# Slot count of the general SBUF tile pool used by the MLP phase

A Trainium2 kernel in Tile, reviewed for correctness before it was run.

## The reference

~~~python
import jax
import jax.numpy as jnp
from jax import lax
import numpy as np
D_MODEL = 2048
BATCH = 1
SEQ = 256
DEPTH = 1
A_HEADS = 8
A_HEAD_DIM = 128
A_WIDTH = A_HEADS * A_HEAD_DIM
MOBA_BLOCK = 256
MOBA_TOPK = 3
MOBA_Q_CHUNK = 16
ROPE_THETA = 500000.0
ROPE_DIM = A_HEAD_DIM // 4
R_HEADS = 8
R_KEY_DIM = 128
R_VAL_DIM = 128
R_KWIDTH = R_HEADS * R_KEY_DIM
R_VWIDTH = R_HEADS * R_VAL_DIM
R_CHUNK = 64
N_BRANCH = 2
D_FF = 4 * D_MODEL
D_IN = 3 * A_WIDTH + 2 * R_KWIDTH + 2 * R_VWIDTH + N_BRANCH * D_MODEL
EPS = 1e-6
kernel_name = "hybrid_moba_hgrn2_gated_merge_block"
def _rmsnorm(x, g):
    x32 = x.astype(jnp.float32)
    y = x32 * lax.rsqrt(jnp.mean(x32 * x32, axis=-1, keepdims=True) + EPS)
    return y.astype(x.dtype) * g
def _rope_tables(seq, dtype):
    pos = jnp.arange(seq, dtype=jnp.float32)
    inv_freq = ROPE_THETA ** (-jnp.arange(0, ROPE_DIM, 2, dtype=jnp.float32) / ROPE_DIM)
    ang = pos[:, None] * inv_freq[None, :]
    return jnp.cos(ang).astype(dtype), jnp.sin(ang).astype(dtype)
def _partial_rope(x, cos, sin):
    half = ROPE_DIM // 2
    x1 = x[..., :half]
    x2 = x[..., half:ROPE_DIM]
    return jnp.concatenate([x1 * cos - x2 * sin, x2 * cos + x1 * sin, x[..., ROPE_DIM:]], axis=-1)
def _moba_attention(q, k, v):
    bsz, nh, seq, hd = q.shape
    s_pad = -(-seq // MOBA_BLOCK) * MOBA_BLOCK
    pad = ((0, 0), (0, 0), (0, s_pad - seq), (0, 0))
    q = jnp.pad(q, pad)
    k = jnp.pad(k, pad)
    v = jnp.pad(v, pad)
    nb = s_pad // MOBA_BLOCK
    kb = k.reshape(bsz, nh, nb, MOBA_BLOCK, hd)
    vb = v.reshape(bsz, nh, nb, MOBA_BLOCK, hd)
    k_mean = jnp.mean(kb.astype(jnp.float32), axis=3)
    gate = jnp.einsum('bhsd,bhnd->bhsn', q.astype(jnp.float32), k_mean)
    q_pos = jnp.arange(s_pad)
    q_blk = q_pos // MOBA_BLOCK
    past = jnp.arange(nb)[None, :] < q_blk[:, None]
    gate = jnp.where(past, gate, -jnp.inf)
    n_top = min(MOBA_TOPK, nb)
    _, top_idx = lax.top_k(gate, n_top)
    top_valid = top_idx < q_blk[:, None]
    own = jnp.broadcast_to(q_blk[:, None], (bsz, nh, s_pad, 1)).astype(top_idx.dtype)
    idx = jnp.concatenate([top_idx, own], axis=-1)
    valid = jnp.concatenate([top_valid, jnp.ones((bsz, nh, s_pad, 1), dtype=bool)], axis=-1)
    n_sel = n_top + 1
    n_chunks = s_pad // MOBA_Q_CHUNK
    def to_chunks(t):
        return jnp.moveaxis(t.reshape(bsz, nh, n_chunks, MOBA_Q_CHUNK, *t.shape[3:]), 2, 0)
    b_ix = jnp.arange(bsz)[:, None, None, None]
    h_ix = jnp.arange(nh)[None, :, None, None]
    offs = jnp.arange(MOBA_BLOCK)
    scale = hd ** -0.5
    def attend(args):
        q_c, idx_c, valid_c, pos_c = args
        k_sel = kb[b_ix, h_ix, idx_c]
        v_sel = vb[b_ix, h_ix, idx_c]
        key_pos = idx_c[..., None] * MOBA_BLOCK + offs
        mask = valid_c[..., None] & (key_pos <= pos_c[None, None, :, None, None])
        logits = jnp.einsum('bhqd,bhqnld->bhqnl', q_c, k_sel, preferred_element_type=jnp.float32) * scale
        logits = jnp.where(mask, logits, -jnp.inf).reshape(bsz, nh, MOBA_Q_CHUNK, n_sel * MOBA_BLOCK)
        p = jax.nn.softmax(logits, axis=-1).reshape(bsz, nh, MOBA_Q_CHUNK, n_sel, MOBA_BLOCK)
        return jnp.einsum('bhqnl,bhqnld->bhqd', p.astype(v_sel.dtype), v_sel)
    out = lax.map(attend, (to_chunks(q), to_chunks(idx), to_chunks(valid), q_pos.reshape(n_chunks, MOBA_Q_CHUNK)))
    out = jnp.moveaxis(out, 0, 2).reshape(bsz, nh, s_pad, hd)
    return out[:, :, :seq]
def _hgrn2(q, f_pre, i, lb):
    bsz, seq, _ = q.shape
    n_chunks = seq // R_CHUNK
    def to_chunks(t, d):
        return t.astype(jnp.float32).reshape(bsz, n_chunks, R_CHUNK, R_HEADS, d).transpose(1, 0, 3, 2, 4)
    qc = to_chunks(jax.nn.silu(q.astype(jnp.float32)), R_KEY_DIM)
    lb_h = lb.reshape(R_HEADS, R_KEY_DIM)[None, None, :, None, :]
    f = lb_h + (1.0 - lb_h) * jax.nn.sigmoid(to_chunks(f_pre, R_KEY_DIM))
    log_f = jnp.log(f)
    kc = 1.0 - f
    vc = to_chunks(i, R_VAL_DIM)
    causal = jnp.tril(jnp.ones((R_CHUNK, R_CHUNK), dtype=bool))[:, :, None]
    def step(state, inp):
        q_t, k_t, v_t, lf_t = inp
        b = jnp.cumsum(lf_t, axis=2)
        diff = b[:, :, :, None, :] - b[:, :, None, :, :]
        decay = jnp.exp(jnp.where(causal, diff, -jnp.inf))
        scores = jnp.einsum('bhtsd,bhsd->bhts', q_t[:, :, :, None, :] * decay, k_t)
        o = jnp.einsum('bhts,bhsv->bhtv', scores, v_t) + jnp.einsum('bhtd,bhdv->bhtv', q_t * jnp.exp(b), state)
        b_last = b[:, :, -1:, :]
        state = jnp.exp(b_last[:, :, 0, :])[..., None] * state + jnp.einsum('bhsd,bhsv->bhdv', k_t * jnp.exp(b_last - b), v_t)
        return state, o
    state0 = jnp.zeros((bsz, R_HEADS, R_KEY_DIM, R_VAL_DIM), jnp.float32)
    _, o = lax.scan(step, state0, (qc, kc, vc, log_f))
    return o.transpose(1, 0, 3, 2, 4).reshape(bsz, seq, R_HEADS, R_VAL_DIM)
def _layer(x, w_in, b_gate, attn_norm_g, q_norm_g, k_norm_g, lb, hgrn_out_norm_g, w_up_a, w_up_r, w_out, mlp_norm_g, w_mlp1, w_mlp2):
    bsz, seq, _ = x.shape
    h = _rmsnorm(x, attn_norm_g)
    proj = h @ w_in
    sizes = [A_WIDTH] * 3 + [R_KWIDTH] * 2 + [R_VWIDTH] * 2 + [D_MODEL] * N_BRANCH
    q_a, k_a, v_a, q_r, f_r, i_r, g_r, gate_a, gate_r = jnp.split(proj, np.cumsum(sizes)[:-1].tolist(), axis=-1)
    def heads(t):
        return t.reshape(bsz, seq, A_HEADS, A_HEAD_DIM)
    cos, sin = _rope_tables(seq, x.dtype)
    q_a = _partial_rope(_rmsnorm(heads(q_a), q_norm_g).transpose(0, 2, 1, 3), cos, sin)
    k_a = _partial_rope(_rmsnorm(heads(k_a), k_norm_g).transpose(0, 2, 1, 3), cos, sin)
    v_a = heads(v_a).transpose(0, 2, 1, 3)
    o_a = _moba_attention(q_a, k_a, v_a).transpose(0, 2, 1, 3).reshape(bsz, seq, A_WIDTH)
    o_r = _hgrn2(q_r, f_r, i_r, lb)
    g_r = jax.nn.sigmoid(g_r.astype(jnp.float32).reshape(bsz, seq, R_HEADS, R_VAL_DIM))
    o_r = (_rmsnorm(o_r, hgrn_out_norm_g.astype(jnp.float32)) * g_r).reshape(bsz, seq, R_VWIDTH).astype(x.dtype)
    merged = jax.nn.sigmoid(gate_a + b_gate[0]) * (o_a @ w_up_a) + jax.nn.sigmoid(gate_r + b_gate[1]) * (o_r @ w_up_r)
    x = x + merged @ w_out
    u = jax.nn.relu(_rmsnorm(x, mlp_norm_g) @ w_mlp1)
    return x + (u * u) @ w_mlp2
def setup_inputs(seed: int = 0) -> dict:
    key = jax.random.key(seed)
    ks = jax.random.split(key, 16)
    f32 = jnp.float32
    def nrm(k, shape, fan_in):
        return jax.random.normal(k, shape, f32) * (fan_in ** -0.5)
    def gain(k, shape):
        return 1.0 + 0.02 * jax.random.normal(k, shape, f32)
    return {
        "x": jax.random.normal(ks[0], (BATCH, SEQ, D_MODEL), f32),
        "w_in": nrm(ks[1], (DEPTH, D_MODEL, D_IN), D_MODEL),
        "b_gate": 0.02 * jax.random.normal(ks[2], (DEPTH, N_BRANCH, D_MODEL), f32),
        "attn_norm_g": gain(ks[3], (DEPTH, D_MODEL)),
        "q_norm_g": gain(ks[4], (DEPTH, A_HEAD_DIM)),
        "k_norm_g": gain(ks[5], (DEPTH, A_HEAD_DIM)),
        "hgrn_lb_logits": 0.5 * jax.random.normal(ks[6], (DEPTH + 1, R_KWIDTH), f32),
        "hgrn_out_norm_g": gain(ks[7], (DEPTH, R_VAL_DIM)),
        "w_up_a": nrm(ks[8], (DEPTH, A_WIDTH, D_MODEL), A_WIDTH),
        "w_up_r": nrm(ks[9], (DEPTH, R_VWIDTH, D_MODEL), R_VWIDTH),
        "w_out": nrm(ks[10], (DEPTH, D_MODEL, D_MODEL), D_MODEL),
        "mlp_norm_g": gain(ks[11], (DEPTH, D_MODEL)),
        "w_mlp1": nrm(ks[12], (DEPTH, D_MODEL, D_FF), D_MODEL),
        "w_mlp2": nrm(ks[13], (DEPTH, D_FF, D_MODEL), D_FF),
    }
def reference(x, w_in, b_gate, attn_norm_g, q_norm_g, k_norm_g, hgrn_lb_logits, hgrn_out_norm_g, w_up_a, w_up_r, w_out, mlp_norm_g, w_mlp1, w_mlp2):
    lb_all = jnp.cumsum(jax.nn.softmax(hgrn_lb_logits.astype(jnp.float32), axis=0), axis=0)
    for l in range(DEPTH):
        x = _layer(x, w_in[l], b_gate[l], attn_norm_g[l], q_norm_g[l], k_norm_g[l], lb_all[l], hgrn_out_norm_g[l], w_up_a[l], w_up_r[l], w_out[l], mlp_norm_g[l], w_mlp1[l], w_mlp2[l])
    return x
_drawn_inputs = setup_inputs
def setup_inputs(seed=0):
    import zlib
    import numpy as np
    out = dict(_drawn_inputs(seed))
    spreads = {}
    factors = {'b_gate': 8.0,
     'attn_norm_g': 7.369,
     'q_norm_g': 8.0,
     'k_norm_g': 8.0,
     'hgrn_lb_logits': 2.976,
     'hgrn_out_norm_g': 31.956,
     'mlp_norm_g': 9.127}
    for name, (base, spread) in spreads.items():
        noise = np.random.default_rng([zlib.crc32(name.encode()), seed]).standard_normal(out[name].shape)
        drawn = base * np.exp(spread * noise) if base else spread * noise
        out[name] = jnp.asarray(drawn.astype(out[name].dtype))
    for name, factor in factors.items():
        out[name] = (out[name] * factor).astype(out[name].dtype)
    return out
~~~

## The kernel before

This version passed the check below.

~~~python
from contextlib import ExitStack
import numpy as np
import concourse.bass as bass
import concourse.tile as tile
from concourse import mybir
from concourse._compat import with_exitstack
F32 = mybir.dt.float32
F32R = mybir.dt.float32r
I32 = mybir.dt.int32
AF = mybir.ActivationFunctionType
OP = mybir.AluOpType
AX = mybir.AxisListType
P = 128
T = 256
D = 2048
KD = D // P
NH = 8
FF = 8192
EPS = 1e-6
NEG = -1e30
UW = 2048
LEVELS = 8
WARM = 11
@with_exitstack
def layer_kernel(ctx: ExitStack, tc: tile.TileContext, xT, vecs, wv, wm, wg, wu, wo, w1, w2, cf, cm, out):
    nc = tc.nc
    cp = ctx.enter_context(tc.tile_pool(name="const", bufs=1))
    wp = ctx.enter_context(tc.tile_pool(name="weights", bufs=3))
    dp = ctx.enter_context(tc.tile_pool(name="spill", bufs=1, space=bass.MemoryType.DRAM))
    catp = ctx.enter_context(tc.tile_pool(name="cat", bufs=1))
    pm = ctx.enter_context(tc.tile_pool(name="pmain", bufs=4, space=bass.MemoryType.PSUM))
    pp = ctx.enter_context(tc.tile_pool(name="pside", bufs=4, space=bass.MemoryType.PSUM))
    early = ExitStack()
    pool = {
        "g": early.enter_context(tc.tile_pool(name="gen", bufs=20)),
        "s": early.enter_context(tc.tile_pool(name="small", bufs=3)),
    }
    cnt = [0]
    def uid(s):
        cnt[0] += 1
        return f"{s}_{cnt[0]}"
    def g4(s, shape=(P, 1024), dt=F32):
        return pool["g"].tile(list(shape), dt, tag="g", name=uid(s))
    def s1(s, dt=F32, n=256):
        return pool["s"].tile([P, n], dt, tag=f"s{n}", name=uid(s), bufs=6 if n == 256 else 3)
    def bank(s, where=pp):
        return where.tile([P, 512], F32, tag="b", name=uid(s))
    units = []
    for u in range(16):
        units.append(wv[u])
    for u in (*range(24, 40), *range(24)):
        units.append(wm[u])
    for u in range(16):
        units.append(wg[u])
    for u in range(16):
        units += [wm[40 + u], wu[u]]
    for u in range(16):
        units.append(wo[u])
    MLP = len(units)
    def rows(k, b):
        half, s, q = k // 8, k // 4 % 2, k % 4
        at = 32 * half + 8 * b
        w = w2[at : at + 8].rearrange("(u s) p f -> s p u f", s=2)[s]
        return w[:, :, q * 512 : (q + 1) * 512]
    split = {}
    raws = {}
    def pieces(u):
        n = 4 if u < 2 else 2 if u < 6 else 1
        w = UW // n
        return [slice(i * w, (i + 1) * w) for i in range(n)]
    def load(u):
        if u >= len(units) or u in raws:
            return
        raws[u] = wp.tile([P, UW], F32, tag="raw", name=f"raw{u}")
        for s in pieces(u):
            if u < 4:
                load_x(u, s)
            nc.sync.dma_start(raws[u][:, s], units[u][:, s])
    xr = []
    def load_x(c, s):
        if s.start == 0:
            xr.append(g4("xr", (P, 4, T)))
        if s.start % 1024 == 0:
            k = slice(s.start // 512, s.start // 512 + 2)
            nc.sync.dma_start(xr[c][:, k, :], xT[c][:, k, :])
    def two_parts(u):
        return [wp.tile([P, UW], F32R, tag=n, name=f"{n}{u}") for n in ("hi", "lo")]
    def cut(u):
        if u >= len(units):
            return
        raw = raws.pop(u)
        hi, lo = two_parts(u)
        for s in pieces(u):
            if u < 4:
                parts_of_x(range(4 * u + s.start // 512, 4 * u + s.stop // 512))
            nc.scalar.activation(hi[:, s], raw[:, s], AF.Copy)
            nc.vector.tensor_sub(lo[:, s], raw[:, s], hi[:, s].bitcast(F32))
        split[u] = (hi, lo)
    AHEAD = 2
    done = [0]
    later = []
    def ahead(u):
        if u < MLP:
            load(u)
            cut(u)
        elif u - MLP < len(later):
            split[u] = later[u - MLP][0]()
    def unit(look=True):
        u = done[0]
        done[0] += 1
        if look:
            ahead(u + AHEAD)
        return split.pop(u)
    side = []
    budget = [0.0]
    def step(allow=2.8):
        budget[0] = min(allow, budget[0] + allow)
        for s in list(side[:2]):
            if budget[0] <= 0:
                break
            c = next(s, None)
            if c is None:
                side.remove(s)
            else:
                budget[0] -= c
    def drain():
        while side:
            for s in list(side):
                if next(s, None) is None:
                    side.remove(s)
    NV = 16 + 16 + 32 + 3 + 16
    vt = cp.tile([P, NV], F32, name="vt")
    nc.scalar.dma_start(vt, vecs)
    warm = pool["g"].tile([P, 512], F32R, tag="g", name="warm")
    nc.vector.memset(warm.bitcast(F32), 0.0)
    pwarm = bank("pwarm")
    for i in range(WARM):
        nc.tensor.matmul(pwarm, warm[:, :P], warm, start=True, stop=True)
    first = cp.tile([P, 1], F32, name="first")
    nc.scalar.activation(first, warm[:, :1].bitcast(F32), AF.Copy)
    for u in range(3):
        load(u)
    ident = cp.tile([P, P], F32, name="ident")
    ahead_consts = pool["s"].tile([P, 768], F32, name="consts", bufs=1)
    cmask = ahead_consts[:, :256]
    rope = ahead_consts[:32, 256:768]
    eye32 = cp.tile([P, 32], I32, name="eye32")
    left = cp.tile([P, 5, 16], I32, name="left")
    def load_consts():
        nc.sync.dma_start(ident, cf[:, :128])
        nc.sync.dma_start(cmask, cf[:, 128:384])
        nc.sync.dma_start(rope, cf[:32, 384:896])
        for b in range(4):
            r = slice(32 * b, 32 * b + 32)
            nc.sync.dma_start(eye32[r], cm[r, 32 * b : 32 * b + 32])
            m = cm[r, 128:].rearrange("p (v c) -> p v c", v=5)
            nc.sync.dma_start(left[r], m[:, :, 16 * b : 16 * b + 16])
    g_in = vt[:, 0:16]
    g_mlp = vt[:, 16:32]
    b_gate = vt[:, 32:64].rearrange("p (a k) -> p a k", a=2)
    g_q, g_k, g_o = (vt[:, 64 + i : 65 + i] for i in range(3))
    lbl = vt[:, 67:83].rearrange("p (a h) -> p a h", a=2)
    ones_r = cp.tile([P, P], F32R, name="ones_r")
    nc.vector.memset(ones_r.bitcast(F32), 1.0)
    ones = cp.tile([P, P], F32, name="ones")
    nc.vector.memset(ones, 1.0)
    eps_t = cp.tile([P, 1], F32, name="eps_t")
    nc.vector.memset(eps_t, EPS)
    lsc_t = cp.tile([P, 1], F32, name="lsc_t")
    nc.vector.memset(lsc_t, float(-0.5 * np.log(128.0)))
    xcat = catp.tile([P, KD, 512], F32R, tag="cat", name="xcat")
    def parts_of_x(ks):
        for k in ks:
            src = xr[k // 4][:, k % 4, :]
            nc.scalar.activation(xcat[:, k, :T], src, AF.Copy, scale=g_in[:, k : k + 1])
            nc.vector.scalar_tensor_tensor(
                xcat[:, k, T:], src, g_in[:, k : k + 1], xcat[:, k, :T].bitcast(F32), op0=OP.mult, op1=OP.subtract
            )
    for u in range(2):
        cut(u)
    def rms_rows(ps, dst, n):
        nc.scalar.activation(dst, ps, AF.Sqrt, scale=1.0 / n, bias=eps_t)
        nc.vector.reciprocal(dst, dst)
    rstd = cp.tile([P, T], F32, name="rstd")
    rcol = cp.tile([P, 2], F32, name="rcol")
    lb = cp.tile([P, 2, NH], F32, name="lb")
    def prepare():
        acc = g4("acc", (P, 4, T))
        for c in range(4):
            if c == 0:
                nc.scalar.activation(acc, xr[0], AF.Square)
            else:
                sq = g4("xsq", (P, 4, T))
                nc.scalar.activation(sq, xr[c], AF.Square)
                nc.vector.tensor_add(acc, acc, sq)
            if c % 2:
                yield 1.2 * c
        ssum = s1("ssum")
        nc.vector.tensor_reduce(ssum, acc.rearrange("p k t -> p t k"), axis=AX.X, op=OP.add)
        yield 1.2
        ps = bank("ps_ss")
        for t in range(2):
            nc.tensor.matmul(ps[:, t : t + 1], ssum[:, t * P : (t + 1) * P], ones[:, :1], start=True, stop=True)
        rms_rows(ps[:, :2], rcol, D)
        ps = bank("ps_ss")
        nc.tensor.matmul(ps[:, :T], ones, ssum, start=True, stop=True)
        rms_rows(ps[:, :T], rstd, D)
        yield 2.2
        lbm = cp.tile([P, NH], F32, name="lbm")
        lbe = cp.tile([P, 2, NH], F32, name="lbe")
        nc.vector.tensor_max(lbm, lbl[:, 0, :], lbl[:, 1, :])
        for i in range(2):
            nc.vector.tensor_sub(lbe[:, i, :], lbl[:, i, :], lbm)
        nc.scalar.activation(lbe, lbe, AF.Exp)
        nc.vector.tensor_add(lbm, lbe[:, 0, :], lbe[:, 1, :])
        nc.vector.reciprocal(lbm, lbm)
        nc.vector.tensor_mul(lb[:, 0, :], lbe[:, 0, :], lbm)
        nc.vector.tensor_scalar(lb[:, 1, :], lb[:, 0, :], -1.0, 1.0, op0=OP.mult, op1=OP.add)
        yield 1.0
    vv, ii = [[g4(n, (P, 1024)) for _ in range(2)] for n in ("v", "i")]
    def leave(c, pst):
        for t in range(2):
            dst = (vv if c < 2 else ii)[t][:, (c % 2) * 512 : (c % 2 + 1) * 512]
            nc.scalar.activation(dst, pst[t], AF.Copy, scale=rcol[:, t : t + 1])
    full = []
    for c in range(4):
        pst = [bank(f"pv{t}", pm) for t in range(2)]
        for q in range(4):
            hi, lo = unit()
            hi, lo = (x.rearrange("p (k f) -> p k f", k=4) for x in (hi, lo))
            for k in range(4):
                kk = 4 * q + k
                for t in range(2):
                    xh = xcat[:, kk, t * P : (t + 1) * P]
                    xl = xcat[:, kk, T + t * P : T + (t + 1) * P]
                    nc.tensor.matmul(pst[t], xh, hi[:, k, :], start=(kk == 0), stop=False)
                    nc.tensor.matmul(pst[t], xh, lo[:, k, :], start=False, stop=False)
                    nc.tensor.matmul(pst[t], xl, hi[:, k, :], start=False, stop=(kk == KD - 1))
            if c == 0 and q == 3:
                load_consts()
                side.append(prepare())
            step(3.6)
            if q == 3 and full:
                leave(*full.pop())
        full.append((c, pst))
    leave(*full.pop())
    def ws(parts, pst=None):
        pst = pst if pst is not None else bank("pw", pm)
        n = len(parts)
        for i, (h, l, cat) in enumerate(parts):
            nc.tensor.matmul(pst, h, cat, start=(i == 0), stop=False)
        for i, (h, l, cat) in enumerate(parts):
            nc.tensor.matmul(pst[:, T:], l, cat[:, :T], start=False, stop=(i == n - 1))
        return pst
    def ws_group(*tiles):
        ps = [bank("pw", pm) for _ in tiles]
        for pst, parts in zip(ps, tiles):
            for i, (h, l, cat) in enumerate(parts):
                nc.tensor.matmul(pst, h, cat, start=(i == 0), stop=False)
        for pst, parts in zip(ps, tiles):
            for i, (h, l, cat) in enumerate(parts):
                nc.tensor.matmul(pst[:, T:], l, cat[:, :T], start=False, stop=(i == len(parts) - 1))
        return ps
    def unit_parts(hi, lo, cats, off=0):
        return [
            (hi[:, off + k * P : off + (k + 1) * P], lo[:, off + k * P : off + (k + 1) * P], c)
            for k, c in enumerate(cats)
        ]
    def summed(pst, dst):
        c = s1("cross")
        nc.scalar.activation(c, pst[:, T:], AF.Copy)
        nc.vector.tensor_add(dst, pst[:, :T], c)
    xcats = [xcat[:, k, :] for k in range(KD)]
    def scaled(dst, pst):
        s = s1("s")
        summed(pst, s)
        nc.vector.tensor_mul(dst, s, rstd)
    def project(*dsts):
        parts = [unit_parts(*unit(), xcats) for _ in dsts]
        for dst, pst in zip(dsts, ws_group(*parts)):
            scaled(dst, pst)
    def to_parts(dst, src, lo_engine=None):
        nc.scalar.activation(dst[0], src, AF.Copy)
        nc.vector.tensor_sub(dst[1], src, dst[0].bitcast(F32))
    orc = [None] * NH
    oac = [None] * NH
    ro = [None] * 2
    qs, fs, kss, qps, sds = [], [], [], [], []
    def enter(g, q, f):
        sg = g4("rsg", (P, 4, T))
        nc.scalar.activation(sg, q, AF.Sigmoid)
        nc.scalar.activation(f, f, AF.Sigmoid)
        nc.vector.tensor_mul(q, q, sg)
        yield 1.2
        for h in range(4):
            hh = 4 * g + h
            nc.vector.tensor_scalar(
                f[:, h, :], f[:, h, :], lb[:, 1, hh : hh + 1], lb[:, 0, hh : hh + 1], op0=OP.mult, op1=OP.add
            )
        ks = g4("rks", (P, 4, T))
        nc.vector.tensor_scalar(ks, f, -1.0, 1.0, op0=OP.mult, op1=OP.add)
        sd = g4("rsd", (P, 8, P))
        nc.gpsimd.memset(sd, 0.0)
        yield 2.1
        qp = g4("rqp", (P, 4, T))
        nc.vector.tensor_mul(qp, q, f)
        for kept, new in ((qs, q), (fs, f), (kss, ks), (qps, qp), (sds, sd)):
            kept.append(new)
        yield 1.2
    def recur():
        while len(sds) < 2:
            yield 0.0
        sxs = []
        near = g4("near", (P, 16, 32))
        nc.gpsimd.memset(near, 0.0)
        cols = [(g, h, t) for g in range(2) for h in range(4) for t in range(2)]
        pd = bank("pd")
        for i, (g, h, t) in enumerate(cols):
            for b in range(4):
                c = slice(t * P + 32 * b, t * P + 32 * b + 32)
                nc.tensor.matmul(
                    pd[32 * b : 32 * b + 32, i * 32 : (i + 1) * 32],
                    kss[g][:, h, c], qs[g][:, h, c], start=True, stop=True,
                )
        nc.vector.copy_predicated(
            near,
            eye32[:, None, :].to_broadcast([P, 16, 32]),
            pd.rearrange("p (i t) -> p i t", i=16),
        )
        yield 0.7
        for lv in range(LEVELS):
            h2 = 1 << lv
            nb = P // (2 * h2)
            if lv < 5:
                pd = bank("pd")
                for i, (g, h, t) in enumerate(cols):
                    for b in range(4):
                        c = slice(t * P + 32 * b, t * P + 32 * b + 32)
                        rhs = qps[g][:, h, c].rearrange("p (n a j) -> p n a j", a=2, j=h2)[:, :, 1, :]
                        dst = pd[32 * b : 32 * b + 32, i * 16 : (i + 1) * 16]
                        nc.tensor.matmul(
                            dst.rearrange("p (n j) -> p n j", j=h2), kss[g][:, h, c], rhs, start=True, stop=True
                        )
                mk = left[:, lv, :].rearrange("p (n j) -> p n j", j=h2)
                dst = near.rearrange("p i (n a j) -> p i n a j", a=2, j=h2)[:, :, :, 1, :]
                nc.vector.copy_predicated(
                    dst,
                    mk[:, None, :, :].to_broadcast([P, 16, 16 // h2, h2]),
                    pd[:, :256].rearrange("p (i n j) -> p i n j", i=16, j=h2),
                )
                if lv == 4:
                    for g in range(2):
                        for b in range(4):
                            r = slice(32 * b, 32 * b + 32)
                            nc.scalar.activation(sds[g][r, :, r], near[r, 8 * g : 8 * g + 8], AF.Copy)
            elif lv < 7:
                pds = [bank("pd")] if lv == 5 else [bank("pd") for _ in range(2)]
                per = 16 // len(pds)
                for i, (g, h, t) in enumerate(cols):
                    pd, at_i = pds[i // per], i % per
                    for n in range(nb):
                        at = n * 2 * h2
                        c = t * P + at
                        nc.tensor.matmul(
                            pd[at : at + h2, at_i * h2 : (at_i + 1) * h2],
                            kss[g][:, h, c : c + h2], qps[g][:, h, c + h2 : c + 2 * h2], start=True, stop=True,
                        )
                for g in range(2):
                    pd, off = (pds[0], 8 * g * h2) if lv == 5 else (pds[g], 0)
                    for n in range(nb):
                        at = n * 2 * h2
                        nc.scalar.activation(
                            sds[g][at : at + h2, :, at + h2 : at + 2 * h2],
                            pd[at : at + h2, off : off + 8 * h2].rearrange("p (i j) -> p i j", i=8), AF.Copy,
                        )
            else:
                for g in range(2):
                    pd = bank("pd")
                    for h in range(4):
                        nc.tensor.matmul(
                            pd[:, h * P : (h + 1) * P], kss[g][:, h, :P], qps[g][:, h, P:], start=True, stop=True
                        )
                    sx = g4("rsx", (P, 4, P))
                    nc.scalar.activation(sx, pd.rearrange("p (h t) -> p h t", h=4), AF.Copy)
                    sxs.append(sx)
                yield 0.1
                break
            kv, qv = ([x.rearrange("p h (n a j) -> p (h n) a j", a=2, j=h2) for x in xs] for xs in (kss, qps))
            tv = [f.rearrange("p h (n a j) -> p (h n) a j", a=2, j=h2)[:, :, :, 0] for f in fs]
            n = tv[0].shape[1]
            for g in range(2):
                nc.vector.tensor_mul(kv[g][:, :, 0, :], kv[g][:, :, 0, :], tv[g][:, :, 1:2].to_broadcast([P, n, h2]))
            for g in range(2):
                nc.vector.tensor_mul(qv[g][:, :, 1, :], qv[g][:, :, 1, :], tv[g][:, :, 0:1].to_broadcast([P, n, h2]))
            for g in range(2):
                nc.vector.tensor_mul(tv[g][:, :, 0], tv[g][:, :, 0], tv[g][:, :, 1])
            yield 4.0
        for g in range(2):
            o = g4("ro", (P, 4, T))
            for b in range(2):
                po = bank("po")
                for j in range(2):
                    h = 2 * b + j
                    hc = slice((4 * g + h) * P, (4 * g + h + 1) * P)
                    nc.tensor.matmul(po[:, j * T : j * T + P], ii[0][:, hc], sds[g][:, 2 * h, :], start=True, stop=True)
                    nc.tensor.matmul(
                        po[:, j * T + P : (j + 1) * T], ii[0][:, hc], sxs[g][:, h, :], start=True, stop=False
                    )
                    nc.tensor.matmul(
                        po[:, j * T + P : (j + 1) * T], ii[1][:, hc], sds[g][:, 2 * h + 1, :], start=False, stop=True
                    )
                nc.scalar.activation(o[:, 2 * b : 2 * b + 2, :], po.rearrange("p (h t) -> p h t", h=2), AF.Copy)
            ro[g] = o
    def head_rms(x, log_scale=0.0):
        sq = g4("sq", (P, 4, T))
        nc.scalar.activation(sq, x, AF.Square)
        yield 0.1
        sh = g4("sqh", (P, 4, T), F32R)
        nc.scalar.activation(sh, sq, AF.Copy)
        sl = g4("sql", (P, 4, T), F32R)
        nc.vector.tensor_sub(sl, sq, sh.bitcast(F32))
        yield 1.2
        for b in range(2):
            pb = bank("pb")
            hs = slice(2 * b, 2 * b + 2)
            nc.tensor.matmul(pb, ones_r, sh[:, hs, :], start=True, stop=False)
            nc.tensor.matmul(pb, ones_r, sl[:, hs, :], start=False, stop=True)
            nc.scalar.activation(
                sq[:, hs, :], pb.rearrange("p (h t) -> p h t", h=2), AF.Ln, scale=1.0 / P, bias=eps_t
            )
        nc.scalar.activation(sq, sq, AF.Exp, scale=-0.5, bias=log_scale)
        yield 0.1
        return sq
    def recur_out(g, sg):
        while ro[g] is None:
            yield 0.0
        o = ro[g]
        rs = yield from head_rms(o)
        nc.vector.scalar_tensor_tensor(o, o, g_o, rs, op0=OP.mult, op1=OP.mult)
        nc.vector.tensor_mul(o, o, sg)
        yield 2.3
        for b in range(2):
            oc = g4("orc", (P, 2, 512), F32R)
            to_parts((oc[:, :, :T], oc[:, :, T:]), o[:, 2 * b : 2 * b + 2, :])
            for j in range(2):
                orc[4 * g + 2 * b + j] = oc[:, j, :]
        yield 1.2
    shuf = [(i + 16) % 32 for i in range(32)]
    def rotate(x):
        r = pool["g"].tile([32, 4, T], F32, tag="g", name=uid("rot"))
        nc.vector.stream_shuffle(r, x[:32], shuf)
        nc.vector.tensor_mul(x[:32], x[:32], rope[:, None, :T].to_broadcast([32, 4, T]))
        yield 2.3
        nc.vector.tensor_mul(r, r, rope[:, None, T:].to_broadcast([32, 4, T]))
        nc.vector.tensor_add(x[:32], x[:32], r)
        yield 2.3
    def attend(g, q, k):
        rq = yield from head_rms(q, lsc_t)
        nc.vector.scalar_tensor_tensor(q, q, g_q, rq, op0=OP.mult, op1=OP.mult)
        yield 1.2
        yield from rotate(q)
        rk = yield from head_rms(k)
        nc.vector.scalar_tensor_tensor(k, k, g_k, rk, op0=OP.mult, op1=OP.mult)
        yield 1.2
        yield from rotate(k)
        nmx = pool["s"].tile([P, 8], F32, tag="c8", name=uid("nmx"), bufs=8)
        sm = pool["s"].tile([P, 8], F32, tag="c8", name=uid("sm"), bufs=8)
        pt = []
        l0 = g4("l0", (P, 4, P))
        l1 = g4("l1", (P, 4, T))
        for t, l in ((0, l0), (1, l1)):
            w = (t + 1) * P
            mk = cmask[:, T - w :]
            per = 512 // w
            for b in range(4 // per):
                pl = bank("pl")
                for j in range(per):
                    h = b * per + j
                    nc.tensor.matmul(
                        pl[:, j * w : (j + 1) * w], q[:, h, t * P : (t + 1) * P], k[:, h, :w], start=True, stop=True
                    )
                nc.vector.tensor_add(
                    l[:, b * per : (b + 1) * per, :],
                    pl.rearrange("p (h s) -> p h s", h=per),
                    mk[:, None, :].to_broadcast([P, per, w]),
                )
            c = slice(4 * t, 4 * t + 4)
            nc.vector.tensor_reduce(nmx[:, c], l, axis=AX.X, op=OP.max, negate=True)
            for h in range(4):
                i = 4 * t + h
                nc.scalar.activation(
                    l[:, h, :], l[:, h, :], AF.Exp, bias=nmx[:, i : i + 1], accum_out=sm[:, i : i + 1]
                )
            yield 1.5 * (t + 1)
            nc.vector.reciprocal(sm[:, c], sm[:, c])
            nc.vector.tensor_mul(l, l, sm[:, c][:, :, None].to_broadcast([P, 4, w]))
            yield 0.6 * (t + 1) + 0.2
            for s in range(t + 1):
                ptr = bank("ptr")
                for h in range(4):
                    nc.tensor.transpose(ptr[:, h * P : (h + 1) * P], l[:, h, s * P : (s + 1) * P], ident)
                d = g4("pt", (P, 4, P))
                nc.scalar.activation(d, ptr.rearrange("p (h t) -> p h t", h=4), AF.Copy)
                pt.append(d)
            yield 0.1
        for b in range(2):
            po = bank("po")
            for j in range(2):
                h = 2 * b + j
                hc = slice((4 * g + h) * P, (4 * g + h + 1) * P)
                nc.tensor.matmul(po[:, j * T : j * T + P], vv[0][:, hc], pt[0][:, h, :], start=True, stop=True)
                nc.tensor.matmul(po[:, j * T + P : (j + 1) * T], vv[0][:, hc], pt[1][:, h, :], start=True, stop=False)
                nc.tensor.matmul(po[:, j * T + P : (j + 1) * T], vv[1][:, hc], pt[2][:, h, :], start=False, stop=True)
            oc = g4("oac", (P, 2, 512), F32R)
            to_parts((oc[:, :, :T], oc[:, :, T:]), po.rearrange("p (h t) -> p h t", h=2))
            for j in range(2):
                oac[4 * g + 2 * b + j] = oc[:, j, :]
        yield 1.2
    def heads(*dsts):
        for d in dsts:
            for h in range(0, 4, 2):
                project(d[:, h, :], d[:, h + 1, :])
                step()
                step()
    for g in range(2):
        q = g4("aq", (P, 4, T))
        k = g4("ak", (P, 4, T))
        heads(q, k)
        side.append(attend(g, q, k))
    for g in range(2):
        q = g4("rq", (P, 4, T))
        f = g4("rf", (P, 4, T))
        heads(q, f)
        side.append(enter(g, q, f))
    side.append(recur())
    for g in range(2):
        sg = g4("sgr", (P, 4, T))
        heads(sg)
        nc.scalar.activation(sg, sg, AF.Sigmoid)
        side.append(recur_out(g, sg))
    ga = []
    for j in range(0, KD, 2):
        if j % 4 == 0:
            gt = g4("ga", (P, 4, T))
        two = [gt[:, j % 4 + i, :] for i in range(2)]
        project(*two)
        ga += two
        step()
        step()
    drain()
    mcat = []
    for j in range(KD):
        gr = s1("gr")
        gate = unit_parts(*unit(), xcats)
        hi, lo = unit()
        pg, pr, pa = ws_group(gate, unit_parts(hi, lo, orc, 1024), unit_parts(hi, lo, oac, 0))
        scaled(gr, pg)
        sig = nc.scalar.activation(gr, gr, AF.Sigmoid, bias=b_gate[:, 1, j : j + 1])
        with tc.issue_after(sig.ins):
            nc.scalar.activation(ga[j], ga[j], AF.Sigmoid, bias=b_gate[:, 0, j : j + 1])
        r = s1("r")
        summed(pr, r)
        nc.vector.tensor_mul(r, r, gr)
        a = s1("a")
        summed(pa, a)
        nc.vector.tensor_mul(a, a, ga[j])
        nc.vector.tensor_add(a, a, r)
        if j % 2 == 0:
            mt = g4("mcat", (P, 2, 512), F32R)
        to_parts((mt[:, j % 2, :T], mt[:, j % 2, T:]), a)
        mcat.append(mt[:, j % 2, :])
    x2cats = []
    EIGHTHS = 8
    ucat = {}
    usum = {}
    upart = {}
    fast = []
    slow = [[bank(f"py{b}{t}") for t in range(2)] for b in range(2)]
    def raw_of(name, src):
        if name[0] == "w":
            r = wp.tile([P, UW], F32, tag="raw", name=uid(name))
        else:
            r = pool["s"].tile([P, UW], F32, tag="raw2", name=uid(name), bufs=2)
        if len(src.shape) == 2:
            nc.sync.dma_start(r, src)
        else:
            nc.sync.dma_start(r.rearrange("p (u f) -> p u f", u=4), src)
        return r
    def halves(r):
        hi, lo = two_parts(uid("w"))
        nc.scalar.activation(hi, r, AF.Copy)
        nc.vector.tensor_sub(lo, r, hi.bitcast(F32))
        return hi, lo
    def first(c, j):
        def prep():
            return halves(raw_of("w1", w1[8 * c + j]))
        def run():
            if j == 0:
                ucat[c] = []
                usum[c] = [g4("uk", (P, 4, T)) for _ in range(2)]
            pst = ws(unit_parts(*unit(), x2cats))
            if c == 0 and j == 0:
                ps2 = bank("ps_ss2", pm)
                nc.tensor.matmul(ps2[:, :T], ones, acc2, start=True, stop=True)
                rms_rows(ps2[:, :T], rstd2, D)
            t = s1("t")
            summed(pst, t)
            nc.vector.scalar_tensor_tensor(t, t, 0.0, rstd2, op0=OP.max, op1=OP.mult)
            u2 = usum[c][j // 4][:, j % 4, :]
            nc.scalar.activation(u2, t, AF.Square)
            if j % 2 == 0:
                ucat[c].append(g4("ucat", (P, 2, 512), F32R))
            ut = ucat[c][j // 2]
            to_parts((ut[:, j % 2, :T], ut[:, j % 2, T:]), u2)
            if j == 7 and c + 1 < EIGHTHS:
                side_sums(c)
        return prep, run
    def side_sums(c):
        (a1, a2), H = usum.pop(c), slice(0, P)
        L = slice(P, T)
        nc.vector.tensor_add(a2[:, :, L], a1[:, :, L], a2[:, :, L])
        nc.vector.tensor_sub(a1[:, :, L], a1[:, :, H], a1[:, :, L])
        nc.vector.tensor_sub(a1[:, :, H], a2[:, :, L], a1[:, :, H])
        nc.vector.tensor_sub(a2[:, :, H], a2[:, :, H], a1[:, :, H])
        parts = []
        for a in (a1, a2):
            h, l = (g4(n, (P, 4, T), F32R) for n in ("sh", "sl"))
            to_parts((h, l), a)
            parts.append((h, l))
        upart[c] = parts
    def of_u(c, half, t):
        r = []
        for k in range(4 * half, 4 * half + 4):
            x = ucat[c][k // 2][:, k % 2, :]
            r.append((x[:, t * P : (t + 1) * P], x[:, T + t * P : T + (t + 1) * P]))
        return r
    def of_sum(c, half, t):
        h, l = upart[c][half]
        return [(h[:, k, t * P : (t + 1) * P], l[:, k, t * P : (t + 1) * P]) for k in range(4)]
    def rows_product(pst, stat, parts, begin, end):
        hi, lo = (w.rearrange("p (u k f) -> p k u f", u=4, k=4) for w in parts)
        for k, (xh, xl) in enumerate(stat):
            nc.tensor.matmul(pst, xh, hi[:, k], start=(begin and k == 0), stop=False)
            nc.tensor.matmul(pst, xh, lo[:, k], start=False, stop=False)
            nc.tensor.matmul(pst, xl, hi[:, k], start=False, stop=(end and k == 3))
    def plain(c, b, half, banks, begin, end):
        def prep():
            return halves(raw_of("w2", rows(2 * c + half, b)))
        def run():
            parts = unit()
            for t in range(2):
                rows_product(banks[t], of_u(c, half, t), parts, begin, end)
        return prep, run
    def seven(c):
        w = {}
        def p_b11():
            w["b11"] = raw_of("b11", rows(2 * c, 0))
            return halves(w["b11"])
        def p_t1():
            w["b12"] = raw_of("b12", rows(2 * c, 1))
            nc.vector.tensor_sub(w["b11"], w["b12"], w["b11"])
            return halves(w["b11"])
        def p_t3():
            w["b22"] = raw_of("w22", rows(2 * c + 1, 1))
            nc.vector.tensor_sub(w["b12"], w["b22"], w["b12"])
            return halves(w["b12"])
        def p_b22():
            return halves(w["b22"])
        def p_t2():
            nc.vector.tensor_sub(w["b11"], w["b22"], w["b11"])
            return halves(w["b11"])
        def p_b21():
            w["b21"] = raw_of("b21", rows(2 * c + 1, 0))
            return halves(w["b21"])
        def p_t4():
            nc.vector.tensor_sub(w["b11"], w["b11"], w["b21"])
            return halves(w["b11"])
        def product(i, stat):
            def run():
                pst = bank(f"ps{i}", pm)
                rows_product(pst, stat(), unit(), True, True)
                if not fast:
                    fast.extend(pool["s"].tile([P, 512], F32, tag="r", name=f"r{n}", bufs=7) for n in range(7))
                r = fast[i - 1]
                if c == 0:
                    nc.scalar.activation(r, pst, AF.Copy)
                else:
                    nc.vector.tensor_add(r, pst, r)
            return run
        return [
            (p_b11, product(1, lambda: of_u(c, 0, 0))),
            (p_t1, product(5, lambda: of_sum(c, 1, 1))),
            (p_t3, product(7, lambda: of_sum(c, 0, 1))),
            (p_b22, product(3, lambda: of_sum(c, 1, 0))),
            (p_t2, product(6, lambda: of_sum(c, 0, 0))),
            (p_b21, product(2, lambda: of_u(c, 1, 0))),
            (p_t4, product(4, lambda: of_u(c, 1, 1))),
        ]
    summed_up = [[None] * 4 for _ in range(2)]
    def combine():
        r1, r2, r3, r4, r5, r6, r7 = fast
        nc.vector.tensor_add(r6, r1, r6)
        nc.vector.tensor_add(r1, r1, r2)
        nc.vector.tensor_add(r3, r3, r5)
        nc.vector.tensor_add(r3, r3, r6)
        nc.vector.tensor_add(r7, r7, r6)
        nc.vector.tensor_sub(r4, r7, r4)
        nc.vector.tensor_add(r5, r7, r5)
        summed_up[0][0], summed_up[0][1], summed_up[1][0], summed_up[1][1] = r1, r3, r4, r5
    back = []
    def turn(b):
        for j in range(4):
            ptr = bank("pt", pm)
            for t in range(2):
                nc.tensor.transpose(ptr[:, t * P : (t + 1) * P], summed_up[t][b][:, j * P : (j + 1) * P], ident)
            d = back[b][:, j, :]
            nc.vector.tensor_add(d, ptr[:, :T], d)
            (nc.scalar if j % 2 else nc.sync).dma_start(out[4 * b + j], d)
    def gather(b, banks, last=False):
        for t in range(2):
            if b < 2:
                d = summed_up[t][b]
                n = 2 if last and t else 1
                for i in range(n):
                    c = slice(i * 512 // n, (i + 1) * 512 // n)
                    nc.vector.tensor_add(d[:, c], banks[t][:, c], d[:, c])
            else:
                d = summed_up[t][b] = g4("acc", (P, 512))
                nc.scalar.activation(d, banks[t], AF.Copy)
    LAST = EIGHTHS - 1
    order = [2, 3, 0, 1]
    ends = {2: slow[0], 3: slow[1]}
    def closing(n, h):
        b = order[n]
        prep = plain(LAST, b, h, None, False, False)[0]
        def run():
            if h == 0 and b < 2:
                ends[b] = [bank(f"pz{t}", pm) for t in range(2)]
            parts = unit()
            for t in range(2):
                rows_product(ends[b][t], of_u(LAST, h, t), parts, h == 0 and b < 2, h == 1)
            if n == 0 and h == 0:
                combine()
                for i in range(4):
                    t = g4("x2", (P, 4, T))
                    nc.gpsimd.dma_start(t, kept[i])
                    back.append(t)
            if h == 1:
                gather(b, ends[b], n == 3)
            elif n > 0:
                turn(order[n - 1])
        return prep, run
    work = [first(0, j) for j in range(8)]
    for c in range(LAST):
        f = [first(c + 1, j) for j in range(8)]
        s7 = seven(c)
        pl = [plain(c, 2 + b, h, slow[b], c == 0 and h == 0, False) for b in range(2) for h in range(2)]
        for name in "fsfpsfsfpsfsfpsfsfp":
            work.append({"f": f, "s": s7, "p": pl}[name].pop(0))
    work += [closing(n, h) for n in range(4) for h in range(2)]
    later.extend(work)
    x2 = []
    for c in range(4):
        t = g4("x2", (P, 4, T))
        nc.gpsimd.dma_start(t, xT[c])
        x2.append(t)
    x2cat = catp.tile([P, KD, 512], F32R, tag="cat", name="x2cat")
    acc2 = cp.tile([P, T], F32, name="acc2")
    for j in range(KD):
        pst = ws(unit_parts(*unit(look=j < KD - 1), mcat))
        d = x2[j // 4][:, j % 4, :]
        nc.vector.tensor_add(d, pst[:, T:], d)
        nc.vector.tensor_add(d, pst[:, :T], d)
        nc.scalar.activation(x2cat[:, j, :T], d, AF.Copy, scale=g_mlp[:, j : j + 1])
        low = nc.vector.scalar_tensor_tensor(
            x2cat[:, j, T:], d, g_mlp[:, j : j + 1], x2cat[:, j, :T].bitcast(F32), op0=OP.mult, op1=OP.subtract
        )
        if j == KD - 1:
            with tc.issue_after(low.ins):
                ahead(done[0] - 1 + AHEAD)
        if j == 0:
            nc.scalar.activation(acc2, d, AF.Square)
        else:
            sq = s1("sq2")
            nc.scalar.activation(sq, d, AF.Square)
            nc.vector.tensor_add(acc2, acc2, sq)
    rstd2 = rstd
    kept = dp.tile([4, P, 4, T], F32, name="kept")
    x2cats.extend(x2cat[:, k, :] for k in range(KD))
    for c in range(4):
        nc.gpsimd.dma_start(kept[c], x2[c])
    early.close()
    pool["g"] = ctx.enter_context(tc.tile_pool(name="gen2", bufs=15))
    pool["s"] = ctx.enter_context(tc.tile_pool(name="small2", bufs=3))
    for _, run in work:
        run()
    turn(order[-1])
def _consts():
    pos = np.arange(T, dtype=np.float32)
    inv = np.float32(500000.0) ** (-np.arange(0, 32, 2, dtype=np.float32) / np.float32(32))
    ang = (pos[:, None] * inv[None, :].astype(np.float32)).astype(np.float32)
    cos, sin = np.cos(ang).astype(np.float32).T, np.sin(ang).astype(np.float32).T
    cf = np.zeros((P, 896), np.float32)
    cf[:, :128] = np.eye(P, dtype=np.float32)
    i = np.arange(P)
    cf[:, 256:384] = np.where(i[None, :] <= i[:, None], 0.0, NEG)
    cf[:32, 384:640] = np.concatenate([cos, cos])
    cf[:32, 640:896] = np.concatenate([-sin, sin])
    cm = np.zeros((P, 128 + 5 * 64), np.int32)
    cm[:, :128] = np.eye(P)
    for lv in range(5):
        h = 1 << lv
        for c in range(64):
            b = (c // h) * 2 * h
            cm[b : b + h, 128 + 64 * lv + c] = 1
    return cf, cm
def _ws(w):
    k, f = w.shape
    return np.ascontiguousarray(w.reshape(k // P, P, f // P, P).transpose(2, 1, 0, 3))
def kernel(**inputs):
    import concourse.bacc as bacc
    from concourse.bass_utils import run_bass_kernel_spmd
    a = {n: np.asarray(v) for n, v in inputs.items()}
    w_in = a["w_in"][0]
    cols = {}
    at = 0
    for n, w in zip(("qa", "ka", "va", "qr", "fr", "ir", "gr", "ga", "gb"), [1024] * 7 + [2048] * 2):
        cols[n] = w_in[:, at : at + w]
        at += w
    wv = np.concatenate([cols["va"], cols["ir"]], axis=1)
    wv = wv.reshape(4, 4, P, 4, 512).transpose(3, 0, 2, 1, 4).reshape(16, P, UW)
    tiles = {n: _ws(cols[n]).reshape(-1, P, UW) for n in ("qa", "ka", "qr", "fr", "gr", "ga", "gb")}
    wm = np.concatenate(
        [tiles[n][4 * g : 4 * g + 4] for g in range(2) for n in ("qr", "fr")]
        + [tiles["gr"]]
        + [tiles[n][4 * g : 4 * g + 4] for g in range(2) for n in ("qa", "ka")]
        + [tiles["gb"]]
    )
    wu = np.stack([_ws(a["w_up_a"][0]), _ws(a["w_up_r"][0])], axis=2).reshape(16, P, UW)
    wo = _ws(a["w_out"][0]).reshape(16, P, UW)
    w1 = _ws(a["w_mlp1"][0]).reshape(64, P, UW)
    w2 = _ws(a["w_mlp2"][0]).reshape(16, P, 4, UW)
    w2 = np.ascontiguousarray(w2.reshape(16, P, 2, 2, UW).transpose(2, 0, 3, 1, 4)).reshape(64, P, UW)
    vecs = np.concatenate(
        [
            a["attn_norm_g"].reshape(16, P).T,
            a["mlp_norm_g"].reshape(16, P).T,
            a["b_gate"].reshape(32, P).T,
            a["q_norm_g"].reshape(P, 1),
            a["k_norm_g"].reshape(P, 1),
            a["hgrn_out_norm_g"].reshape(P, 1),
            a["hgrn_lb_logits"].reshape(16, P).T,
        ],
        axis=1,
    )
    xT = a["x"][0].T.reshape(4, 4, P, T).transpose(0, 2, 1, 3)
    cf, cm = _consts()
    arrays = {
        "xT": xT, "vecs": vecs, "wv": wv, "wm": wm, "wg": tiles["ga"], "wu": wu, "wo": wo,
        "w1": w1, "w2": w2, "cf": cf, "cm": cm,
    }
    arrays = {n: np.ascontiguousarray(v) for n, v in arrays.items()}
    nc = bacc.Bacc("TRN2", target_bir_lowering=False, num_devices=1)
    args = [
        nc.dram_tensor(n, v.shape, mybir.dt.from_np(v.dtype), kind="ExternalInput").ap() for n, v in arrays.items()
    ]
    out = nc.dram_tensor("out", (16, P, T), F32, kind="ExternalOutput").ap()
    with tile.TileContext(nc) as tc:
        layer_kernel(tc, *args, out)
    r = run_bass_kernel_spmd(nc, [arrays], core_ids=[0])
    got = np.asarray(r.results[0]["out"])
    return np.ascontiguousarray(got.reshape(D, T).T)[None]
~~~

## The change

After the attention, recurrence and merge work, the kernel closes its early SBUF pools and opens `gen2` and `small2` for the MLP phase. The change gives `gen2` one more 4 KiB slot, 16 in place of 15. One more of the `uk`, `ucat`, `sh`/`sl`, `x2` and `acc` tiles can then be live at once. The scheduler can let the next eighth's activations start before the previous eighth's operands are released, which should shorten waits on the TensorEngine.

~~~diff
--- before.py
+++ after.py
@@ -789,9 +789,9 @@
     x2cats.extend(x2cat[:, k, :] for k in range(KD))
     for c in range(4):
         nc.gpsimd.dma_start(kept[c], x2[c])
     early.close()
-    pool["g"] = ctx.enter_context(tc.tile_pool(name="gen2", bufs=15))
+    pool["g"] = ctx.enter_context(tc.tile_pool(name="gen2", bufs=16))
     pool["s"] = ctx.enter_context(tc.tile_pool(name="small2", bufs=3))
     for _, run in work:
         run()
     turn(order[-1])
~~~

## The check

The check is the build for the chip, then a run in the instruction-level simulator with its race detector on. The run must end, and the outputs must be finite and agree with the reference within bounds. The ways it can end:

A. it passes
B. a data race: two accesses to the same memory (SBUF, PSUM or DRAM) that nothing orders, a PSUM bank conflict among them
C. a semaphore race: a wait that different increments can meet, or an increment or clear that is not ordered with a wait and can change what the wait sees
D. deadlock or hang: instructions wait on each other for ever, whether the build finds the cycle, the simulator stops, or the run times out
E. NaN or inf turns up in an output or on the way
F. wrong values: finite, but they differ from the reference by more than the check allows
G. a read of memory that was never written or still holds another tile's data, or an access out of bounds
H. the build refuses the kernel: no space, an operand or instruction that the hardware rules do not allow, or a check of the builder such as low-precision accumulation
I. the chip stops the program with an error

## The review, before the run

Only a pool size changes. No instruction, shape, operand or issue order in the source moves, so the main risk is SBUF space.

**SBUF budget in the MLP phase, bytes per partition**
- `wp`, `bufs=3`: tags `raw`, `hi` and `lo`, each `[P, UW]` in 4 bytes, so 3 × 3 × 8192 = 73,728.
- `catp`: one `[P, KD, 512]` slot shared by `xcat` and `x2cat`, 16 × 512 × 4 = 32,768.
- `small2`: three tags.
  - `s256`, `bufs=6`: 6 × 1024 = 6,144.
  - `raw2`, `bufs=2`: 2 × 8192 = 16,384. It holds `b11`, `b12` and `b21`; names that start with "w" go to `wp`.
  - `r`, `bufs=7`, `[P, 512]`: 7 × 2048 = 14,336.
  - Together 36,864.
- `gen2`: every tile has tag `g`. The largest shapes are `(P, 4, T)` and `(P, 2, 512)`, which are 4096 each. Fifteen slots take 61,440 and sixteen take 65,536.
- `const`:
  - `vt` 332, `ident` 512, `eye32` 128, `left` 320, `ones_r` 512, `ones` 512, `rstd` 1024, `acc2` 1024.
  - `lb` 64, `lbe` 64, `lbm` 32, `rcol` 8, and `first`, `eps_t` and `lsc_t` 4 each.
  - Together 4,544 before any padding.

`const`, `weights` and `cat` are entered on `ctx` and live to the end. `dp` is in DRAM, and `pm` and `pp` are in PSUM.

The total before the change is 73,728 + 32,768 + 36,864 + 61,440 + 4,544 = 209,344. After it the total is 213,440.

The Trainium skill's SBUF page gives 224 KiB active per partition, less 16 KiB of DMA-descriptor scratch, so about 208 KiB or 212,992 bytes. The old version leaves 3,648 bytes free. The new slot needs 4,096, so the new version is over by 448 bytes. Without `const`, the other pools come to exactly 204 KiB, leaving 4,096 bytes for the 4,544 of constants. Padding of the small tiles makes the excess larger.

**Can anything give the space back?**
- `early.close()` runs before `gen2` opens, so `gen` (20 × 4096 = 81,920) and `small` (6,144 + 3,072 + 256) are already released. The early phase itself needs about 202,400 bytes and fits.
- `rstd2 = rstd` is already an alias, and `x2cat` already shares the `cat` slot.
- `ident`, `ones`, `rstd` and `acc2` are needed after the switch. `eye32`, `left` and `lb` are dead by then, but they sit in `cp`, which stays open.
- The kernel issues `nc.gpsimd.dma_start` for `kept` and `x2`, so the descriptor scratch is really in use.

**Other places checked**
- Slot deadlock: the requests are unchanged and one slot is added. Fifteen slots completed, so nothing here suggests a new cycle.
- Races: tile dependencies still order reuse of each slot, and the DRAM tile `kept` is written and read through the same tracked tile.
- PSUM: `pm` and `pp` hold four one-bank slots each, eight banks in all, unchanged.
- Matmul accumulation flags and the long-lived `slow` banks are unchanged.
- Uninitialised reads: `fast` tiles are written with a copy at `c == 0` before any add, and each `uk` half is fully written before `side_sums`.
- Numerics: every operation and the accumulation order of each bank are the same.

The place that deserves least trust is `tc.tile_pool(name="gen2", bufs=16)`. The one doubt is whether the allocator's true limit is slightly above 208 KiB, because the margin is under half a KiB. If the limit is as documented, allocation fails while the kernel is built and no instruction is simulated.

Chances: A 9%, B 1%, C 0.5%, D 1.5%, E 0.5%, F 0.5%, G 0.5%, H 86%, I 0.5%.

Forecast: H.

## The result

The version was refused by the build.

~~~text
ValueError: Not enough space for pool "small2" with 36 kb per partition, max_allocated=0 in MemoryType.SB. There was 35.28125 kb per partition left
  Pool allocated at kernel.py:794
  line 869, in kernel: layer_kernel(tc, *args, out)
~~~

## Why

**The fault.** The line `pool["g"] = ctx.enter_context(tc.tile_pool(name="gen2", bufs=16))` asks for one slot more than SBUF can hold next to the other pools. The message names the pool opened on the following line, `small2`. `gen2` is opened first and takes its space, and `small2` gets what remains. Counting from the diff's hunk header, kernel.py:794 is the `small2` line.

**The request for `small2`, per partition:**
- `s256`: 6 slots of 1024 bytes, 6,144.
- `raw2`: 2 slots of 8192 bytes, 16,384.
- `r`: 7 slots of 2048 bytes, 14,336.

The sum is 36,864 bytes, which is exactly the 36 kb in the message.

**What was left.** The message gives 35.28125 kb, or 36,128 bytes. The shortfall is 0.71875 kb, or 736 bytes.

One `gen2` slot is 4,096 bytes, because the largest tiles of tag `g` are `(P, 4, T)` and `(P, 2, 512)` in 4-byte types. With 15 slots, 39.28125 kb would have been left, and `small2` would have fitted with 3.28125 kb to spare. That agrees with the earlier version passing. The sixteenth slot needs 4 kb, which is more than that spare.

**Who holds the rest.** The other SBUF pools open at that point are:
- `weights`: 73,728 bytes.
- `cat`: 32,768 bytes.
- `gen2`: 65,536 bytes.
- `const`: 4,544 bytes by tile shapes.

`early.close()` has already released `gen` and `small`, so it is not at fault.

Taking 208 KiB as the usable size, 36,416 bytes should be left. The tool reports 288 fewer. Rounding each small tile in `const` up to 32 bytes accounts for 128 of them. The other 160 are not explained by anything shown: they may be other reserved bytes or a slightly different limit. The verdict does not depend on them, because the tool's own two numbers decide it. The meaning of `max_allocated=0` is not settled either.

**The repair.** No repaired version is shown. The smallest one is `bufs=15` again, which is the earlier version, and that version passed. It cures the cause, because the space is then really there.

To keep sixteen slots, at least 736 bytes must be freed. `ones_r` (512 bytes) is read only in `head_rms`, and `left` (320 bytes) only in `recur`. Both generators have finished by `drain()`, yet both tiles sit in `cp`, which stays open to the end. Allocating the two from the early `small` pool would release 832 bytes at `early.close()` and leave about 96 spare. This is not run. Whether a sixteenth slot would make the kernel faster is also not shown.

The matmul flags, the PSUM banks and the `kept` round trip have nothing to do with the refusal.

## On a chip

The build refuses the kernel, so there is no program to load and nothing can go wrong on a chip. The limit is a real one: the Trainium skill's SBUF page gives 224 KiB per partition less 16 KiB of DMA-descriptor scratch, and the code issues GpSimd DMAs that use such scratch. What an allocation forced past the limit would overwrite is not shown.

## The review in hindsight

The review was right, in the letter and in the cause. The deciding step was summing every pool open after `early.close()` and setting the growth against the free space: "The old version leaves 3,648 bytes free. The new slot needs 4,096". The message implies 3,360 bytes free before the change.

There is one small inaccuracy and one omission. The review gave the excess as 448 bytes and closed with "the margin is under half a KiB", but the measured shortfall is 736 bytes. It had itself noted that padding "makes the excess larger" without adding it up; 32-byte rounding of `vt`, `rcol`, `first`, `eps_t` and `lsc_t` alone adds 128.

It rightly pointed at the `gen2` line as the place of least trust, but did not say that the refusal would name the pool opened on the next line. `gen2` still fits, and it is `small2`, opened after it, that finds too little.

## What to carry to other kernels

When a change raises `bufs`, multiply the largest tile of each tag by its slot count, add up every SBUF pool that is open together with it, those opened later included, and compare the result with about 208 KiB per partition on trn2. Include the constants pool with its padding: here a few KiB of constants and one 4 KiB slot decided the outcome. The pool named in the error is the one that found no room, and it may be an unchanged pool opened after the one that grew. Constants that are dead by a later phase still hold their bytes while their pool stays open.
